# A change to a kernel

A Trainium2 kernel in raw Bass. Each change is traced through the code before it is run; then its result is given, and at the end why.

## The inputs

From the reference program:

~~~python
D_MODEL = 1024
BATCH = 1
SEQ = 1024
DEPTH = 1
DEC_BATCH = 8
DEC_SEQ = 4
PAST_LEN = 8192
PAGE_SIZE = 128
DN_HEADS = 8
DN_HEAD_DIM = 64
DN_WIDTH = DN_HEADS * DN_HEAD_DIM
QKV_DIM = 3 * DN_WIDTH
CONV_W = 4
DN_CHUNK = 64
S5_GROUP_CH = 16
S5_WIDTH = D_MODEL // 2
S5_GROUPS = S5_WIDTH // S5_GROUP_CH
S5_STATE = 64
IN_COLS = QKV_DIM + DN_WIDTH + 2 * DN_HEADS + S5_WIDTH + 2 * D_MODEL
MOE_GROUPS = 4
EXPERTS_PER_GROUP = 8
N_EXPERTS = MOE_GROUPS * EXPERTS_PER_GROUP
TOP_K = 2
EXPERT_FF = 256
RMS_EPS = 1e-6
L2_EPS = 1e-6
kernel_name = 'hybrid_gdn_s5_hmoe_step'
~~~

The reference program's inputs, by name, type and shape:

~~~text
x_prompt: float32 [1, 1024, 1024]
x_sample: float32 [8, 4, 1024]
state_conv: float32 [1, 8, 3, 1536]
state_delta: float32 [1, 8, 8, 64, 64]
state_ssm_re: float32 [1, 8, 32, 64]
state_ssm_im: float32 [1, 8, 32, 64]
norm_mix_w: float32 [1, 1024]
w_in: float32 [1, 1024, 4624]
conv_w: float32 [1, 4, 1536]
a_log: float32 [1, 8]
dt_bias: float32 [1, 8]
head_norm_w: float32 [1, 64]
w_a_up: float32 [1, 512, 1024]
s5_lambda_re: float32 [1, 32, 64]
s5_lambda_im: float32 [1, 32, 64]
s5_log_step: float32 [1, 32]
s5_b_re: float32 [1, 32, 64, 16]
s5_b_im: float32 [1, 32, 64, 16]
s5_c_re: float32 [1, 32, 16, 64]
s5_c_im: float32 [1, 32, 16, 64]
s5_d: float32 [1, 512]
w_glu: float32 [1, 512, 512]
w_b_up: float32 [1, 512, 1024]
w_o: float32 [1, 1024, 1024]
norm_ffn_w: float32 [1, 1024]
w_router_coarse: float32 [1, 1024, 4]
w_router_fine: float32 [1, 1024, 32]
w_expert_up: float32 [1, 32, 1024, 512]
w_expert_down: float32 [1, 32, 256, 1024]
norm_final_w: float32 [1024]
~~~

## The kernel

This version passes the check below. Parts that the changes do not touch are left out, as marked.

~~~python
from contextlib import ExitStack
import concourse.bass as bass
from concourse import mybir
F32 = mybir.dt.float32
I32 = mybir.dt.int32
ALU = mybir.AluOpType
ACT = mybir.ActivationFunctionType
AX = mybir.AxisListType.X
D = 1024
SEQ = 1024
NB, TS = 8, 4
NS = NB * TS
NT = SEQ + NS
KD = D // 128
TT_ = (NT + 127) // 128
# ... lines 16 to 26 left out
L = 8
K5 = SEQ // L
KS = K5 + NB
NG, EG = 4, 8
E = NG * EG
FF = 256
EPS = 1e-6
NTILE = (2 * NT + E * 127) // 128
# ... lines 35 to 50 left out
def hybrid_step(nc, x_p, x_s, st_conv, st_delta, st_re, st_im, norm_mix, w_in, conv_w, a_log, dt_bias, head_norm,
# ... lines 52 to 55 left out
    with ctx:
# ... lines 57 to 74 left out
        h2_d = dram("h2_d", (NT, D))
        x_d = dram("x_d", (E * 128, D))
        idx_d = dram("idx_d", (NTILE * 128, 1))
        y_d = dram("y_d", (NTILE * 128, D))
# ... lines 79 to 89 left out
        arena = sb("arena", [128, ARENA])
        def at(off, *dims):
            n = 1
            for d in dims:
                n *= d
            v = arena[:, off:off + n]
            if len(dims) == 2:
                return v.rearrange("p (a b) -> p a b", a=dims[0])
            if len(dims) == 3:
                return v.rearrange("p (a b c) -> p a b c", a=dims[0], b=dims[1])
            return v
# ... lines 101 to 106 left out
        R = STG + 2 * L * KS
        xt = [at(R + i * D, D) for i in range(TT_)]
        xsq = at(R + TT_ * D, D)
        scale_of = [at(R + (TT_ + 1) * D + 128 * i, 128) for i in range(2)]
# ... lines 111 to 175 left out
        r += HP * NT
        KN, VN = at(r, HP, NC_, C), at(r + 4096, HP, NC_, C)
        r += 8192
        NA = at(r, C, C)
        PRo = r + 4096
        PR = at(PRo, 2048)
        gc_row = at(ARENA - 1124, SEQ)
        TP = at(r + 6144, C, C)
        S2 = [at(r + 6144 + i * 512, HP, 128) for i in range(2)]
        TB_ORDER = (3, 0, 1, 2)
        NAb = at(r, 2 * (HC * C + HC)).rearrange("p (s x) -> p s x", s=2)
        TPb = at(r + 6144, 2 * (HC * C + HC)).rearrange("p (s x) -> p s x", s=2)
        TB = [at(o, NC_, 128) for o in (r, r + 2048, r + 4096, R + 6400)]
        Td = [at(o, 8, 128) for o in (r + 14336, r + 6144)]
        NAz = [at(r + 7168 + i * 1024, 8, 128) for i in range(2)]
        QTm = [at(r + 9216 + i * 512, 512) for i in range(2)]
        r += 10240
        KQ = at(r, HP, NC_, C)
        G0, G1, chunk_on = at(r, NT), at(r + NT, NT), at(r + 2 * NT, SEQ)
        r += 4096
        assert r <= ARENA, (r, ARENA)
        W_O = at(0, KD, D)
        WAU = at(WR, 4, D)
        MIX = at(R, KD, NT)
        q = R + 8448 + HP * NT
        WBU = at(q, 4, D)
        x1 = at(q, TT_, D)
        GT = [[at(q + 9216 + (2 * i + j) * NT, NT) for j in range(2)] for i in range(2)]
        ZT = [at(q + 9216 + 4 * NT, NT), at(q + 9216 + 5 * NT, NT)]
        SQ2, RN2 = [at(R + i * NT, NT) for i in range(2)], [at(R + (2 + i) * NT, NT) for i in range(2)]
        OSN = at(ARENA - 1124, HP, 128)
        Y2 = at(q + 8192 + 10240, 4, NT)
        assert q + 18432 + 4 * NT <= ARENA
        NWE = 3
        WU = [at(i * 6144, KD, 2 * FF) for i in range(NWE)]
        WD = [at(i * 6144 + 4096, 2, D) for i in range(NWE)]
        q2 = NWE * 6144
        xg = [at(q2 + i * D, D) for i in range(2)]
        xgT = [at(q2 + 2048 + i * D, KD, 128) for i in range(2)]
        yo = [at(q2 + 4096 + i * D, D) for i in range(2)]
        gact = [at(q2 + 6144 + i * FF, FF) for i in range(2)]
        hact = [at(q2 + 6656 + i * FF, FF) for i in range(2)]
        hactT = [at(q2 + 7168 + i * 256, 2, 128) for i in range(2)]
        assert q2 + 7680 <= q
        JF = at(2 * TT_ * D, D)
        q += 9216
        h2T = [at(q + i * D, KD, 128) for i in range(2)]
        WRr = at(q + 2048, KD, 36)
# ... lines 224 to 232 stand in the diff
        q += D
        off = [q]
        def small(*dims):
            n = 1
            for d in dims:
                n *= d
            off[0] += n
            return at(off[0] - n, *dims)
        lg, lf = small(TT_, NG), small(TT_, NG, EG)
        m4, p4, ohg, sc4 = small(TT_), small(TT_), small(TT_, NG), small(TT_, NG)
        fs, fm, oh8, sc8 = small(TT_, EG), small(TT_, EG), [small(TT_, EG) for _ in range(2)], small(TT_, EG)
        m8, w12, e2 = [small(TT_) for _ in range(2)], [small(TT_) for _ in range(2)], small(TT_)
        E12 = [small(TT_, NG, EG) for _ in range(2)]
        Mt, Pfx, slot, sc32 = small(TT_, E), small(TT_, E), small(TT_, E), small(TT_, E)
        tot, tiles, incl, before, cnt, e_slot = [small(E) for _ in range(6)]
        zero = sb("zero", [128, 128])
        te_i = sb("te_i", [1, NTILE + 1], I32)
        NOV = NTILE - E
        SKIP = 8192.0
        pos, y_pos = small(2, TT_), small(TT_)
# ... lines 253 to 258 stand in the diff
        N1 = sb("N1", [128, 4, HP, NC_])
        gcP = sb("gcP", [128, 2, C])
        dlB = sb("dlB", [128, HP, NC_])
        abp = sb("abp", [H, 4])
        VS = sb("VS", [128, 3, TS, NB])
        CV = sb("CV", [128, 2, 3 + 3 * NB])
        st = sb("st", [128, 8])
        P = ctx.enter_context(nc.psum_tensor("P", [128, 8, 512], F32))
        s_const = sem("s_const")
        s_par = sem("s_par")
        s_par2 = sem("s_par2")
        s_xsq = sem("s_xsq")
        s_xs = sem("s_xs")
        s_w = [sem(f"s_wr{i}") for i in range(NWR)]
        s_job = sem("s_job")
        s_jev = sem("s_jev")
        s_6 = sem("s_6")
        s_6f = sem("s_6f")
        s_7 = sem("s_7")
        s_7f = sem("s_7f")
        s_dve = sem("s_dve")
        s_act = sem("s_act")
        s_stg = [sem("s_stg0"), sem("s_stg1")]
        s_ud = sem("s_ud")
        s_U = sem("s_U")
        s_disc = sem("s_disc")
        s_disca = sem("s_disca")
        s_P7 = sem("s_P7")
        s_Wp = sem("s_Wp")
        s_HB = sem("s_HB")
        s_y5 = sem("s_y5")
        s_ygd = sem("s_ygd")
        s_ygT = sem("s_ygT")
        s_gl = sem("s_gl")
        s_y2 = [sem("s_y2a"), sem("s_y2b")]
        s_fin = sem("s_fin")
        s_ctz = sem("s_ctz")
        s_CT = sem("s_CT")
        s_gla = sem("s_gla")
        s_glu = sem("s_glu")
        s_gluo = sem("s_gluo")
        s_out = sem("s_out")
        s_free = sem("s_free")
        s_abp = sem("s_abp")
        s_ab = sem("s_ab")
        s_ab2 = sem("s_ab2")
        s_gcd = sem("s_gcd")
        s_pairm = sem("s_pairm")
        s_pair = sem("s_pair")
# ... lines 308 to 340 left out
        s_rf = sem("s_rf")
        s_sm = sem("s_sm")
        s_o2 = sem("s_o2")
        s_os = sem("s_os")
        s_wau = sem("s_wau")
        s_wbu = sem("s_wbu")
        s_gt = [sem("s_gt0"), sem("s_gt1")]
        s_ya = sem("s_ya")
        s_yf = sem("s_yf")
        s_mix = sem("s_mix")
        s_wo = sem("s_wo")
        s_xr = [sem("s_xr0"), sem("s_xr1")]
        s_x = [sem(f"s_xt{i}") for i in range(3)] + s_z + s_gt + s_xr
        s_wb = sem("s_wb")
        s_wt = sem("s_wt")
        s_x1 = sem("s_x1")
        s_sq3 = sem("s_sq3")
        s_h2 = sem("s_h2")
        s_h2d = [sem("s_h2d0"), sem("s_h2d1")]
        s_h2s = [s_ygd, s_U]
        H2S = [16 * L * 4, 16 * L]
        s_io = sem("s_io")
        s_ex = sem("s_ex")
        s_exa = sem("s_exa")
        s_M = sem("s_M")
        s_pos = sem("s_pos")
        s_zid = sem("s_zid")
        s_sct = sem("s_sct")
        s_idn = sem("s_idn")
        s_idx = sem("s_idx")
        s_te = sem("s_te")
        s_yz = sem("s_yz")
        s_wd = [sem(f"s_wd{i}") for i in range(NWE)]
        s_xg = [sem("s_xg0"), sem("s_xg1")]
        s_up = sem("s_up")
        s_ga = sem("s_ga")
        s_ha = sem("s_ha")
        s_dn = sem("s_dn")
        s_yoa = sem("s_yoa")
        s_yov = sem("s_yov")
        s_yod = [sem("s_yod0"), sem("s_yod1")]
        s_yg = [sem(f"s_yg{i}") for i in range(3)]
        s_acc = sem("s_acc")
        s_sqf = sem("s_sqf")
        s_yout = sem("s_yout")
        s_yst = [sem("s_yst0"), sem("s_yst1")]
        s_wf = sem("s_wf")
        s_out4 = s_yst + [s_wo, s_wf]
        STORED = (0, 0, 16, 16)
# ... lines 390 to 395 stand in the diff
        s_qsd = [sem("s_qsd0"), sem("s_qsd1")]
        s_inv = sem("s_inv")
        s_na = sem("s_na")
        s_naz = [sem("s_naz0"), sem("s_naz1")]
        s_db = sem("s_db")
        s_dr = sem("s_dr")
        s_kzz = sem("s_kzz")
        s_vs = sem("s_vs")
        s_px = sem("s_px")
        s_cvo = [sem("s_cvo0"), sem("s_cvo1")]
        N7_X = 3 + 4 + L + 6
        N7_Y = GA // 2
        N_CONST = 16
        COL_Z, COL_AB = QKV, QKV + DN
        COL_U = COL_AB + 2 * H
        COL_G = COL_U + SW
        JOBS = [("u", j) for j in range(4)] + [("z", j) for j in range(4)] + [("g", j) for j in range(8)]
        N_JOBS_S5 = len(JOBS)
        J_W, J_Y = 5, 12
        AB = len(JOBS)
        JOBS += [("ab", 0)] + [(kind, 0) for kind in "qkv"] + [(kind, hp) for hp in range(1, HP) for kind in "qk"]
        JOBS += [("v", hp) for hp in range(1, HP)]
        N_JOBS_QKV = len(JOBS)
        JOBS += [("g", 8 + j) for j in range(8)]
        N_JOBS = len(JOBS)
        QSTEPS = range(AB, N_JOBS_QKV + 2)
        def job_col(kind, j):
            return {"u": COL_U, "z": COL_Z, "g": COL_G, "q": 0, "k": DN, "v": 2 * DN}[kind] + 128 * j
        def w_count(n):
            return 16 * (n // NWR + 1 + (n >= AB and n % NWR == AB % NWR))
        def up_count(i):
            return w_count(max(n for n in range(N_JOBS) if n % NWR == i % NWE)) + 16 * (i // NWE + 1)
        def post1(m):
            return JOBS[m] if AB < m < N_JOBS_QKV else None
        def f_tile(m):
            kind, hp = JOBS[m]
            return {"q": 0, "k": HP, "v": 2 * HP}[kind] + hp
# ... lines 433 to 438 stand in the diff
            return P[:, 2 * (p // 2):2 * (p // 2) + 2, :]
        w_view = w_in[0].rearrange("(k p) n -> p k n", p=128)
        def QK_COUNT(m):
            return sum(kind != "v" for kind, _ in JOBS[AB + 1:m + 1])
        def KZ_COUNT(m):
            return sum(kind != "q" for kind, _ in JOBS[AB + 1:m + 1])
        n7_scan = N7_X + N7_Y + 1 + 12 + sum({"q": 1 + 1, "k": 1 + 2 + 2 + 1, "v": 1 + 2 + 1}[k] for k, _ in
                                       JOBS[AB + 1:N_JOBS_QKV]) + 2 * HP
        def N7_R(i):
            return n7_scan + NC_ + i + 1
        def expert_tiles(eng, run):
            run(0, E)
            eng.wait_ge(s_te, 1)
            count = eng.value_load(te_i[0:1, NTILE:NTILE + 1], min_val=0, max_val=NTILE)
            for lo in range(E, NTILE, TGROUP):
                with eng.If(count > lo):
                    run(lo, lo + TGROUP)
        X_PARTS, Z_PARTS = 4, 8
        EARLY = NWE
        sent = {}
        block = ctx.enter_context(nc.Block())
        @block.gpsimd
        def _(pool):
            link = Count(pool, s_const)
            link(pool.memset(shift_id[:], 0.0))
            link(pool.affine_select(out=shift_id[:], in_=shift_id[:], compare_op=ALU.not_equal, fill=1.0, base=0,
                                    pattern=[[-1, 128 + (L - 1) * GC]], channel_multiplier=1))
            link(pool.memset(cst[:, 0:1], EPS))
            link(pool.memset(cst[:, 1:2], PI / 2))
            link(pool.memset(cst[:, 2:3], 1.0))
            link(pool.memset(head_ones[:], 0.0))
            link(pool.memset(head_ones[0:64, 0:64], 1.0))
            link(pool.memset(head_ones[64:128, 64:128], 1.0))
            link(pool.memset(head_sel[:], 0.0))
            link(pool.affine_select(out=head_sel[:], in_=head_sel[:], compare_op=ALU.not_equal, fill=1.0, base=0,
                                    pattern=[[-2, HP], [-1, 2], [0, 64]], channel_multiplier=1))
            link(pool.memset(later[:], 1.0))
            link(pool.affine_select(out=later[:], in_=later[:], compare_op=ALU.is_ge, fill=0.0, base=-1,
                                    pattern=[[1, 128]], channel_multiplier=-1))
            link(pool.memset(ones[:], 1.0))
            link(pool.memset(zero[:], 0.0))
            pool.sem_inc(s_yz, 1)
            for b in range(2):
                link(pool.memset(stage[b].rearrange("p (s k) -> p s k", s=L)[:, 0:L - TS, K5:KS], 0.0))
            pl = Count(pool, s_pool)
            pool.wait_ge(s_HB, 1)
            for d in range(2):
                pl(pool.memset(Hz[d], 0.0))
# ... lines 487 to 519 left out
                    pl(pool.memset(ring[b], 0.0))
            pool.sem_inc(s_rings, 1)
            for c in range(NC_):
                for ring, src, q, used in ((KB, KN, 1, s_wT), (VB, VN, 0, s_vu), (KDr, KN, 2, s_ou)):
                    if c >= 2:
                        pool.wait_ge(used, c - 1)
                    for b in range(2):
                        h = slice(64 * b, 64 * b + 64)
                        ins = pool.tensor_tensor(ring[c % 2][h, :, h], src[h, :, c, :],
                                                 N1[h, q, :, c].unsqueeze(2).broadcast_to([64, HP, 64]), ALU.mult)
                        if b == 0:
                            pl(ins)
                    ins.then_inc(s_kb, 1)
                    pool.wait_ge(s_kb, 3 * c + 1 + (KB, VB, KDr).index(ring))
            pool.wait_ge(s_mix, 1)
            pl(pool.iota(tok_i[:], pattern=[[128, TT_]], base=0, channel_multiplier=1))
            pl(pool.iota(des_i[:], pattern=[[1, NTILE]], base=0, channel_multiplier=0))
            pl(pool.memset(idx_n[:], 0.0))
            pool.sem_inc(s_io, 1)
            pool.wait_ge(s_yz, 1 + 16 * (X_PARTS + Z_PARTS))
            for i in range(TT_):
                n = rows(i)
                pool.wait_ge(s_h2, i + 1)
                pool.wait_ge(s_pos, i + 1)
                for j in range(2):
                    pool.indirect_dma_start(x_d, bass.IndirectOffsetOnAxis(pos_i[0:n, j, i:i + 1], 0), h2[i % 2][0:n, :],
                                            None, bounds_check=E * 128 - 1, oob_is_err=False).then_inc(s_h2d[i % 2], 16)
            for b in range(2):
                pool.wait_ge(s_h2d[b], 32 * ((TT_ + 1 - b) // 2))
            def further_rows():
                pool.wait_ge(s_zid, 16)
                for b in range(2):
                    pool.wait_ge(s_h2s[b], H2S[b] + 16 * ((TT_ + 1 - b) // 2))
                for i in range(TT_):
                    n = rows(i)
                    for j in range(2):
                        pool.indirect_dma_start(idx_d, bass.IndirectOffsetOnAxis(ypos_i[0:n, j, i:i + 1], 0),
                                                tokf[0:n, i:i + 1], None).then_inc(s_sct, 16)
                pool.wait_ge(s_idx, 1)
            def run(lo, hi):
                if lo == E:
                    further_rows()
                for i in range(lo, hi):
                    if i >= 2:
                        pool.wait_ge(s_xgT7, i - 1)
                        pool.wait_ge(s_xgT6, i - 1)
                    if i < E:
                        pool.dma_start(xg[i % 2], x_d[128 * i:128 * i + 128, :]).then_inc(s_xg[i % 2], 16)
# ... lines 568 to 576 stand in the diff
                    pool.wait_ge(s_job, N_JOBS + (p - GDEPTH) // 2 + 1)
# ... lines 578 to 586 stand in the diff
            def bank6():
                if n6[0]:
                    pe.wait_ge(s_6f, n6[0])
                n6[0] += 1
                return P[:, 6, :]
            def bank7():
                if n7[0]:
                    pe.wait_ge(s_7f, n7[0])
                n7[0] += 1
                return P[:, 7, :]
            def job(n, between=None):
                pe.wait_ge(s_w[n % NWR], w_count(n))
                if n >= 2:
                    pe.wait_ge(s_jev, n - 1)
                if post1(n - 2) and JOBS[n - 2][0] != "v":
                    pe.wait_ge(s_ssr, QK_COUNT(n - 2))
                b = NBK * (n % 2)
                w = wring[n % NWR]
                p = 64 if JOBS[n][0] == "ab" else 128
                for k in range(KD):
                    f, l = k == 0, k == KD - 1
                    for j in range(NBK):
                        m = pe.matmul(P[0:p, b + j, 0:TBK], w[:, k, 0:p], hT[:, k, TBK * j:TBK * j + TBK], start=f, stop=l)
                    if l:
                        m.then_inc(s_job, 1)
                    if between:
                        between(k)
            pe.wait_ge(s_const, 2)
            pe.wait_ge(s_par, 16 * 5)
            pe.transpose(bank6()[:, 0:65], PARN[0:65, :], ident[0:65, 0:65]).then_inc(s_6, 1)
            def first_job(j, k0):
                if (j, k0) == (0, 0):
                    pe.wait_ge(s_w[0], w_count(0))
                for k in range(k0, k0 + 4):
                    m = pe.matmul(P[:, j, 0:TBK], wring[0][:, k, :], hT[:, k, TBK * j:TBK * j + TBK], start=k == 0,
                                  stop=k == KD - 1)
                if (j, k0) == (NBK - 1, 4):
                    m.then_inc(s_job, 1)
            for i in range(TT_):
                n = rows(i)
                b = 6 - 2 * (i % 2)
                pe.wait_ge(s_xs, i + 1)
                pe.wait_ge(s_6f, max(i, 1))
                for k in range(KD):
                    m = pe.matmul(P[:, b + k // 4, 128 * (k % 4):128 * (k % 4) + n], xt[i][0:n, 128 * k:128 * k + 128],
                                  scale_of[i % 2][0:n, 0:n], start=True, stop=True)
                m.then_inc(s_6, 1)
                if i in (4, 5):
# ... lines 635 to 751 left out
            def samples(m):
                pe.wait_ge(s_vs, m - AB)
                pe.transpose(bank7()[0:NS, 0:128], VS[:, "qkv".index(JOBS[m][0])].rearrange("p t n -> p (t n)"),
# ... lines 755 to 930 left out
            def router(i):
# ... lines 932 to 934 left out
                for k in range(KD):
                    m = pe.matmul(bank[0:n, 0:NG + E], h2T[i % 2][:, k, 0:n], WRr[:, k, :], start=k == 0, stop=k == KD - 1)
                m.then_inc(s_6, 1)
            def places(i):
                pe.wait_ge(s_M, i + 1)
                bank = bank6()
                m = pe.matmul(bank[:, 0:E], later[:], Mt[:, i, :], start=True, stop=i == 0)
                if i > 0:
                    m = pe.matmul(bank[:, 0:E], ones[:], Pfx[:, i, :], start=False, stop=True)
                if i == TT_ - 1:
                    m = pe.matmul(bank[:, E:2 * E], ones[:], tot, start=True, stop=True)
# ... lines 946 to 972 left out
                                         ident)
                    m.then_inc(s_b, 1)
            def down(i):
                pe.wait_ge(s_hat, i + 1)
                pe.wait_ge(s_wd[i % NWE], 16 * (i // NWE + 1))
                if i >= 2:
                    pe.wait_ge(s_yoa, i - 1)
                    pe.wait_ge(s_yov, i - 1)
                b = 2 + 2 * (i % 2)
                for o in range(2):
                    for k in range(2):
                        m = pe.matmul(P[:, b + o, :], hactT[i % 2][:, k, :], WD[i % NWE][:, k, 512 * o:512 * o + 512],
                                      start=k == 0, stop=k == 1)
                m.then_inc(s_dn, 1)
            def run(lo, hi):
                if lo == E:
                    pe.wait_ge(s_idn, 16)
                    pe.transpose(bank6()[:, 0:NTILE], idx_n[:], ident[0:NTILE, 0:NTILE]).then_inc(s_6, 1)
                gathered(lo)
                for i in range(lo, hi):
                    pe.wait_ge(s_w[i % NWE], up_count(i))
                    pe.wait_ge(s_xgT6, i + 1)
                    pe.wait_ge(s_xgT7, i + 1)
                    if i >= 2:
                        pe.wait_ge(s_ha, i - 1)
                    for k in range(KD):
                        m = pe.matmul(P[:, i % 2, :], xgT[i % 2][:, k, :], WU[i % NWE][:, k, :], start=k == 0,
                                      stop=k == KD - 1)
                    m.then_inc(s_up, 1)
                    if i + 1 < hi:
                        gathered(i + 1)
                    if i > lo:
                        down(i - 1)
                    pe.wait_ge(s_ha, i + 1)
                    bank = bank6()
                    for k in range(2):
                        m = pe.transpose(bank[:, 128 * k:128 * k + 128], hact[i % 2][:, 128 * k:128 * k + 128], ident)
                    m.then_inc(s_6, 1)
                down(hi - 1)
                pe.wait_ge(s_yoa, hi)
                pe.wait_ge(s_yov, hi)
            expert_tiles(pe, run)
            pe.wait_ge(s_mix, 2)
            for p, i in enumerate(ORDER):
                if not summed_by_pe(p):
                    continue
                for o in range(2):
                    pe.matmul(bank_sum(p)[:, o, :], ident, x1[:, i, 512 * o:512 * o + 512], start=True, stop=False)
# ... lines 1021 to 1027 stand in the diff
        def _(dve):
            link = Count(dve, s_dve)
            n6 = [0]
            def bank6():
                n6[0] += 1
                dve.wait_ge(s_6, n6[0])
                return P[:, 6, :]
            def read6(ins):
                ins.then_inc(s_6f, 1)
                dve.wait_ge(s_6f, n6[0])
            for d in range(2):
                link(dve.memset(CTp[d], 0.0))
            dve.sem_inc(s_ctz, 1)
            read6(dve.tensor_copy(par[:], bank6()[:, 0:65]))
            def h_tile(i):
                n = rows(i)
                b = 6 - 2 * (i % 2)
                v = P[:, b:b + 2, :].rearrange("p a (k t) -> p (a k) t", k=4)[:, :, 0:n]
                dve.wait_ge(s_6, 2 + i)
                dve.tensor_tensor(hT[:, :, 128 * i:128 * i + n], v,
                                  par[:, W_MIX:W_MIX + KD].unsqueeze(2).broadcast_to([128, KD, n]),
                                  ALU.mult).then_inc(s_6f, 1)
                dve.wait_ge(s_6f, 2 + i)
            dve.wait_ge(s_const, 2)
            for i in range(TT_):
                n = rows(i)
                a = 4 * (i % 2)
                dve.wait_ge(s_xsq, 2 * (i + 1))
                link(dve.reciprocal(st[0:n, a + 3:a + 4], st[0:n, a + 2:a + 3]))
                dve.tensor_scalar(scale_of[i % 2][0:n, 0:n], ident[0:n, 0:n], st[0:n, a + 3:a + 4], None,
                                  ALU.mult).then_inc(s_xs, 1)
                dve.wait_ge(s_xs, i + 1)
                if i >= 1:
                    h_tile(i - 1)
            h_tile(TT_ - 1)
            n6[0] = 1 + TT_
            q = [SM[0:GA, i, :] for i in range(12)]
            lr, li = LAM[0:GA, 0, :], LAM[0:GA, 1, :]
            dve.wait_ge(s_par2, 16 * (11 + 2 * GA))
            dve.wait_ge(s_disca, 1)
            dtb = LAM[0:GA, 2, 0:2].unsqueeze(2).broadcast_to([GA, 2, 64])
            v2 = lambda t: t.rearrange("p (b s) -> p b s", b=2)
            link(dve.tensor_tensor(v2(q[0]), v2(lr), dtb, ALU.mult))
            link(dve.tensor_tensor(v2(q[1]), v2(li), dtb, ALU.mult))
            link(dve.tensor_scalar(q[2], q[1], 1 / (2 * PI), MAGIC, ALU.mult, ALU.add))
            link(dve.tensor_scalar(q[2], q[2], MAGIC, None, ALU.subtract))
            for part in (6.28125, 0.0019350051879882812, 3.0199159819567e-07):
                link(dve.scalar_tensor_tensor(q[1], q[2], -part, q[1], ALU.mult, ALU.add))
            link(dve.tensor_scalar(q[1], q[1], 3.1415925, -3.1415925, ALU.min, ALU.max))
# ... lines 1077 to 1108 left out
            small = (sq[:, 2, :], sq[:, 3, :])
            link(dve.memset(Pw[0][:, 0, :], 1.0))
            link(dve.memset(Pw[1][:, 0, :], 0.0))
            for j in range(L):
                cmul([Pw[d][:, j + 1, :] for d in range(2)], [Pw[d][:, j, :] for d in range(2)], ab, small)
# ... lines 1114 to 1126 left out
            cmul(un[1], un[0], un[0], small)
            cmul(un[2], un[1], un[1], small)
            cmul(un[1], un[2], un[2], small)
# ... lines 1130 to 1132 left out
            def powers(m):
# ... lines 1134 to 1138 left out
                if 2 * m < K5:
                    cmul(nxt, cur, cur, small)
# ... lines 1141 to 1262 left out
            def invert(lo, hi):
# ... lines 1264 to 1269 left out
                for i in range(lo, hi):
# ... lines 1271 to 1425 left out
            def router(i):
# ... lines 1427 to 1430 left out
                read6(dve.tensor_copy(lf[0:n, i].rearrange("p a b -> p (a b)"), bk[0:n, NG:NG + E]))
# ... lines 1432 to 1434 left out
            link(dve.tensor_scalar(desf, tilef[:, 0:EG], -1.0, float(EG), ALU.mult, ALU.add))
            link(dve.tensor_scalar(e_slot, tilef[:, 0:E], 128.0, None, ALU.mult))
# ... lines 1437 to 1441 left out
            def choose(i):
# ... lines 1443 to 1445 left out
                first_largest(group, lg[:, i, :], m4[:, c], sc4[:, i, :], e2[:, c], NG)
# ... lines 1447 to 1449 left out
                first_largest(oh8[0][:, i, :], fs[:, i, :], m8[0][:, c], sc8[:, i, :], e2[:, c], EG)
                link(dve.scalar_tensor_tensor(fm[:, i, :], oh8[0][:, i, :], -1e30, fs[:, i, :], ALU.mult, ALU.add))
                link(dve.tensor_reduce(m8[1][:, c], fm[:, i, :], AX, ALU.max))
                first_largest(oh8[1][:, i, :], fm[:, i, :], m8[1][:, c], sc8[:, i, :], e2[:, c], EG)
# ... lines 1454 to 1463 left out
            def places(i):
                bk = bank6()
                link(dve.tensor_scalar(sc32[:, 0, :], bk[:, 0:E], 128.0, SKIP, ALU.is_ge, ALU.mult))
                ins = dve.tensor_tensor(slot[:, i, :], bk[:, 0:E], e_slot, ALU.add)
                if i < TT_ - 1:
                    read6(ins)
                else:
                    link(ins)
                    read6(dve.tensor_copy(cnt, bk[:, E:2 * E]))
# ... lines 1473 to 1479 left out
            for i in range(TT_):
# ... lines 1481 to 1496 left out
                if i >= 2:
                    dve.wait_ge(s_h2d[i % 2], 32 * (i // 2))
                    dve.wait_ge(s_h2s[i % 2], H2S[i % 2] + 16 * (i // 2))
                    dve.wait_ge(s_7, N7_R(i - 2))
                dve.scalar_tensor_tensor(h2[i % 2][0:n, :], x1[0:n, i, :], st[0:n, a + 3:a + 4], WB[0:n, :], ALU.mult,
                                         ALU.mult).then_inc(s_h2, 1)
            places(TT_ - 2)
            router(TT_ - 1)
            choose(TT_ - 1)
            places(TT_ - 1)
            bc = lambda t, n: t.unsqueeze(2).broadcast_to([128, TT_, n])
            dve.tensor_tensor(sc4, lg, bc(m4, NG), ALU.subtract).then_inc(s_ex, 1)
            dve.tensor_tensor(m8[1], m8[1], m8[0], ALU.subtract).then_inc(s_ex, 1)
            dve.wait_ge(s_ex, 2)
            def mixing_weights():
                dve.wait_ge(s_exa, 2)
                link(dve.tensor_reduce(p4, sc4, AX, ALU.add))
                link(dve.tensor_scalar(e2, m8[1], 1.0, None, ALU.add))
                link(dve.tensor_tensor(p4, p4, e2, ALU.mult))
                link(dve.reciprocal(w12[0], p4))
                link(dve.tensor_tensor(w12[1], w12[0], m8[1], ALU.mult))
            def further_tiles():
                link(dve.tensor_scalar(tiles, cnt, 1 / 128, 63.5 / 128, ALU.mult, ALU.add))
                link(dve.tensor_scalar(tiles, tiles, MAGIC, MAGIC, ALU.add, ALU.subtract))
                link(dve.tensor_scalar(tiles, tiles, 1.0, 0.0, ALU.subtract, ALU.max))
                link(dve.tensor_tensor_scan(incl, ones[:, 0:E], tiles, 0.0, ALU.mult, ALU.add))
                link(dve.tensor_tensor(before, incl, tiles, ALU.subtract))
            def owners(h):
                nt = NOV // 2
                t = slice(nt * h, nt * h + nt)
                done = sc32[0:1, 0:nt, :]
                link(dve.tensor_tensor(done, incl[0:1].unsqueeze(1).broadcast_to([1, nt, E]),
                                       tilef[0:1, t].unsqueeze(2).broadcast_to([1, nt, E]), ALU.is_le))
                link(dve.tensor_reduce(o_te[0:1, t], done, AX, ALU.add))
            def tile_table():
                link(dve.tensor_scalar(o_te[0:1], o_te[0:1], float(E - 1), None, ALU.min))
                link(dve.tensor_copy(te_i[:, E:NTILE], o_te[0:1]))
                link(dve.tensor_scalar(incl, incl, float(E), None, ALU.add))
                link(dve.tensor_copy(te_i[:, NTILE:NTILE + 1], incl[0:1, E - 1:E]))
                link(dve.tensor_scalar(before, before, 128.0, 128.0 * (E - 1), ALU.mult, ALU.add))
            def result_rows(j):
                e_of = lambda v: v.unsqueeze(1).broadcast_to([128, TT_, E])
                link(dve.tensor_tensor(sc32, g(E12[j]), e_of(e_slot), ALU.mult))
                link(dve.tensor_reduce(e2, sc32, AX, ALU.add))
                link(dve.tensor_tensor(sc32, g(E12[j]), e_of(before), ALU.mult))
                link(dve.tensor_reduce(y_pos, sc32, AX, ALU.add))
                link(dve.tensor_tensor(y_pos, y_pos, e2, ALU.subtract))
                link(dve.tensor_scalar(y_pos, y_pos, SKIP, None, ALU.subtract))
# ... lines 1545 to 1550 stand in the diff
                    dve.wait_ge(s_up, i - 1)
                dve.tensor_copy(xgT[i % 2][:, 0:4].rearrange("p a b -> p (a b)"), bk).then_inc(s_xgT6, 1)
                dve.wait_ge(s_xgT6, i + 1)
                dve.sem_inc(s_6f, 1)
            def down(i):
                dve.wait_ge(s_dn, i + 1)
                if i >= 2:
                    dve.wait_ge(s_yod[i % 2], 16 * (i // 2))
                dve.tensor_copy(yo[i % 2][:, 512:1024], P[:, 3 + 2 * (i % 2), :]).then_inc(s_yov, 1)
            def run(lo, hi):
                if lo == E:
                    read6(dve.tensor_copy(idx_i[:], bank6()[:, 0:NTILE]))
                    dve.sem_inc(s_idx, 1)
                gathered(lo)
                for i in range(lo, hi):
                    if i + 1 < hi:
                        gathered(i + 1)
                    dve.wait_ge(s_ga, i + 1)
                    dve.tensor_tensor(hact[i % 2], gact[i % 2], P[:, i % 2, FF:2 * FF], ALU.mult).then_inc(s_ha, 1)
                    if i == 1:
                        mixing_weights()
                        further_tiles()
                    if i == 2:
                        owners(0)
                        owners(1)
                        tile_table()
                    if i in (3, 4):
                        result_rows(i - 3)
                    if i == 4:
                        dve.sem_inc(s_te, 1)
                    if i == 6:
                        for p in range(1, TT_, 2):
                            for j in range(2):
                                m = dve.tensor_scalar(DG[:, 2 * (p // 2) + j, :], ident, w12[j][:, ORDER[p]:ORDER[p] + 1], None,
                                                      ALU.mult)
                        m.then_inc(s_mix, 1)
                    if i > lo:
                        down(i - 1)
                    bk = bank6()
                    dve.tensor_copy(hactT[i % 2].rearrange("p a b -> p (a b)"), bk[:, 0:2 * 128]).then_inc(s_hat, 1)
                    dve.wait_ge(s_hat, i + 1)
                    dve.sem_inc(s_6f, 1)
                down(hi - 1)
            expert_tiles(dve, run)
            dve.wait_ge(s_wf, 16)
            def combine(p):
                i = ORDER[p]
# ... lines 1598 to 1605 stand in the diff
                n = rows(i)
                a = 4 * (p % 2)
                dve.wait_ge(s_sqf, 2 * (p + 1))
                link(dve.reciprocal(st[0:n, a + 3:a + 4], st[0:n, a + 2:a + 3]))
                if p >= 4:
                    dve.wait_ge(s_out4[p % 4], STORED[p % 4] + 16 * (p // 4))
                o = bank_sum(p).rearrange("p a b -> p (a b)") if summed_by_pe(p) else x1[0:n, i, :]
                dve.scalar_tensor_tensor(yout[p % 4][0:n], o, st[0:n, a + 3:a + 4], WF[0:n, :], ALU.mult,
                                         ALU.mult).then_inc(s_yout, 1)
            for p in range(0, TT_, 2):
                combine(p)
                if p > 0:
                    normed(p - 1)
                normed(p)
        @block.scalar
        def _(act):
            link = Count(act, s_act)
            n7 = [0]
            nstg = [0]
            pending = [[], []]
            def bank7():
                n7[0] += 1
                act.wait_ge(s_7, n7[0])
                return P[:, 7, :]
            def read7(ins):
                ins.then_inc(s_7f, 1)
                act.wait_ge(s_7f, n7[0])
            def stage_free():
                for sm, value in pending[nstg[0] % 2]:
                    act.wait_ge(sm, value)
                pending[nstg[0] % 2] = []
                return stage[nstg[0] % 2]
            def send(sems, *copies):
                b = nstg[0] % 2
                for dst, src in copies:
                    act.dma_start(dst, src).then_inc(sems[b], 16)
                    sent[sems[b]] = sent.get(sems[b], 0) + 16
                pending[b].append((sems[b], sent[sems[b]]))
                nstg[0] += 1
            def spill(dst, width):
                send(s_stg, (dst, stage[nstg[0] % 2][:, 0:width]))
            blocks3 = lambda v: v.rearrange("p (a b) -> p a b", a=NBK)
            def evacuate(n, func):
                act.wait_ge(s_job, n + 1)
                o = stage_free()
                b = NBK * (n % 2)
                act.activation(blocks3(o[:, 0:NT]), P[:, b:b + NBK, 0:TBK], func).then_inc(s_jev, 1)
                act.wait_ge(s_jev, n + 1)
# ... lines 1654 to 1661 left out
            for i in range(TT_):
# ... lines 1663 to 1669 left out
                act.activation(st[0:n, a + 2:a + 3], st[0:n, a:a + 1], ACT.Sqrt, scale=1.0 / D,
# ... lines 1671 to 1785 left out
            for n in QSTEPS:
# ... lines 1787 to 1809 left out
                if post1(m):
# ... lines 1811 to 1826 left out
                    act.activation(VS[:, "qkv".index(kind)].rearrange("p t n -> p n t"),
# ... lines 1828 to 1838 left out
                if post1(m):
# ... lines 1840 to 1842 left out
                    send(s_qsd, (qs_d["qkv".index(kind)].rearrange("t n f -> (t n) f")[:, 128 * hp:128 * hp + 128],
# ... lines 1844 to 1937 left out
            for i in range(TT_):
# ... lines 1939 to 1945 left out
                act.activation(junk[0:n, :], x1[0:n, i, :], ACT.Square, accum_out=st[0:n, a:a + 1]).then_inc(s_sq3, 1)
                act.wait_ge(s_sq3, 2 * i + 1)
                act.activation(st[0:n, a + 2:a + 3], st[0:n, a:a + 1], ACT.Sqrt, scale=1.0 / D,
# ... lines 1949 to 1961 left out
            def down(i):
                act.wait_ge(s_dn, i + 1)
                if i >= 2:
                    act.wait_ge(s_yod[i % 2], 16 * (i // 2))
# ... lines 1966 to 1968 left out
                act.dma_start(y_d[128 * i:128 * i + 128, :], yo[i % 2]).then_inc(s_yod[i % 2], 16)
            def run(lo, hi):
                gathered(lo)
                for i in range(lo, hi):
# ... lines 1973 to 1976 left out
                    if i + 1 < hi:
# ... lines 1978 to 1980 left out
                down(hi - 1)
            act.wait_ge(s_yz, 1 + 16 * (X_PARTS + Z_PARTS))
            expert_tiles(act, run)
            for p, i in enumerate(ORDER):
                n = rows(i)
                a = 4 * (p % 2)
                if summed_by_pe(p):
                    act.wait_ge(s_job, N_JOBS + p // 2 + 1)
                    o = bank_sum(p).rearrange("p a b -> p (a b)")
# ... lines 1990 to 1996 left out
                act.activation(st[0:n, a + 2:a + 3], st[0:n, a:a + 1], ACT.Sqrt, scale=1.0 / D,
                               bias=cst[0:n, 0:1]).then_inc(s_sqf, 1)
        @block.sync
        def _(sp):
# ... lines 2001 to 2037 left out
            def cleared(rows_, count):
                sp.wait_ge(s_yz, 1)
                sp.dma_start(rows_.rearrange("(p t) d -> p (t d)", p=128).rearrange("p (a b) -> p a b", b=128),
                             zero[:].unsqueeze(1).broadcast_to([128, count * D // 128 // 128, 128])).then_inc(s_yz, 16)
            for n in range(8, J_Y + 3):
                weights(n)
                if 9 <= n < 9 + X_PARTS:
                    part = E * 128 // X_PARTS
# ... lines 2046 to 2062 left out
            for n in range(N_JOBS_S5, N_JOBS_QKV):
# ... lines 2064 to 2067 left out
                if AB < n <= AB + Z_PARTS:
                    part = (NTILE - E) * 128 // Z_PARTS
                    first = 128 * E + part * (n - AB - 1)
                    cleared(y_d[first:first + part], part)
# ... lines 2072 to 2160 left out
            for i in range(TT_):
# ... lines 2162 to 2165 left out
                if i == 1:
                    sp.dma_start(WB, norm_ffn.broadcast_to([128, D])).then_inc(s_wb, 16)
                    sp.dma_start(WRr[:, :, 0:NG], w_rc[0].rearrange("(k p) n -> p k n", p=128)).then_inc(s_wb, 16)
                    sp.dma_start(WRr[:, :, NG:NG + E], w_rf[0].rearrange("(k p) n -> p k n", p=128)).then_inc(s_wb, 16)
                if i >= 1:
                    sp.wait_ge(s_h2, i)
                    sp.dma_start(h2_d[128 * i - 128:128 * i, :], h2[(i - 1) % 2]).then_inc(s_h2s[(i - 1) % 2], 16)
            sp.wait_ge(s_h2, TT_)
            sp.dma_start(h2_d[128 * (TT_ - 1):NT, :], h2[(TT_ - 1) % 2][0:rows(TT_ - 1), :]).then_inc(s_h2s[(TT_ - 1) % 2], 16)
            sp.dma_start(WF, norm_final.rearrange("(a d) -> a d", a=1).broadcast_to([128, D])).then_inc(s_wf, 16)
            sp.wait_ge(s_io, 1)
            sp.dma_start(idx_d.rearrange("(t p) a -> t (p a)", p=128), idx_n[:]).then_inc(s_zid, 16)
            def expert(i):
# ... lines 2179 to 2181 left out
                e = i if i < E else sp.value_load(te_i[0:1, i:i + 1], min_val=0, max_val=E - 1)
# ... lines 2183 to 2189 left out
            def run(lo, hi):
                if lo == E:
                    sp.wait_ge(s_sct, 16 * 2 * TT_)
                    sp.dma_start(idx_n[:], idx_d.rearrange("(t p) a -> t (p a)", p=128)).then_inc(s_idn, 16)
                for i in range(max(lo, EARLY), hi):
                    expert(i)
            expert_tiles(sp, run)
            for p, i in enumerate(ORDER):
                sp.wait_ge(s_yout, p + 1)
                dst = y_p[0, 128 * i:128 * i + 128, :] if i < 8 else y_s.rearrange("b t d -> (b t) d")
                sp.dma_start(dst, yout[p % 4][0:rows(i), :]).then_inc(s_out4[p % 4], 16)
# ... lines 2201 to 2208 left out
_OUTS = [(1, SEQ, D), (NB, TS, D), (1, 1, 3, QKV), (1, 1, H, DH, DH), (1, 1, G, P5), (1, 1, G, P5),
         (1, NB, 3, QKV), (1, NB, H, DH, DH), (1, NB, G, P5), (1, NB, G, P5)]
def kernel(**inputs):
# ... lines 2212 to 2224 left out
    return tuple(r.results[0][f"out_{i}_dram"] for i in range(len(_OUTS)))
~~~

## The check

Each version is built for the chip and then run in the instruction-level simulator with its race detector on. The run must end, and the outputs must be finite and agree with the reference within bounds. A version can fail by a data race, a semaphore race, a deadlock, NaN or inf, wrong values, a read of memory that it has not written, or a refusal by the build. The simulator fills memory that was never written with NaN and refuses most reads of bytes that still belong to an earlier tile.

## Change 1, to the kernel above

~~~diff
--- before.py
+++ after.py
@@ -224,9 +224,10 @@
         yg = [at(i * D, D) for i in range(2 * TT_)]
         xr = [at(q + 2336 + i * D, D) for i in range(2)]
         h2 = [at(q + 4384 + i * D, D) for i in range(2)]
-        yout = [at(q + 4384 + i * D, D) for i in range(4)]
+        yout = [at(6144 + i * D, D) for i in range(4)]
         DG = h2T[0]
-        junk = yout[2]
+        junk = at(q + 6432, D)
+        early_rows = [at(o, D) for o in (q + 1024,) + tuple(q + 2336 + i * D for i in range(6)) + (q + 9504,)]
         WF = at(q + 8480, D)
         q += 9504
         WB = at(q, D)
@@ -253,6 +254,7 @@
         pos_i, ypos_i, idx_i, tok_i, des_i = [small(n).bitcast(I32) for n in (2 * TT_, 2 * TT_, NTILE, TT_, NTILE)]
         pos_i = pos_i.rearrange("p (a b) -> p a b", a=2)
         ypos_i = ypos_i.rearrange("p (a b) -> p a b", a=2)
+        ylate_i = small(2 * TT_).bitcast(I32).rearrange("p (a b) -> p a b", a=2)
         tokf, desf, tilef, idx_n, o_te = small(TT_), small(EG), small(NTILE), small(128)[0:NTILE], small(NOV)
         assert off[0] <= ARENA, off[0]
         PX = sb("PX", [128, 4, 2, C])
@@ -390,6 +392,7 @@
         GDEPTH = 5
         s_yg5 = s_yg + s_h2d
         GATHERED = [0, 0, 0] + [32 * ((TT_ + 1 - b) // 2) for b in range(2)]
+        GATHERED[3] += 16 * 8
         s_hat = sem("s_hat")
         s_xgT6 = sem("s_xgT6")
         s_xgT7 = sem("s_xgT7")
@@ -433,6 +436,10 @@
         def rows(i):
             return min(128, NT - 128 * i)
         ORDER = [TT_ - 1] + list(range(TT_ - 1))
+        SOON = (2, 4, 6, 8)
+        CUT = 28
+        def rows_of(p, j):
+            return early_rows[2 * SOON.index(p) + j] if p in SOON else yg[2 * ORDER[p] + j]
         def summed_by_pe(p):
             return p % 2 == 1
         def bank_sum(p):
@@ -568,9 +575,19 @@
                     else:
                         pool.indirect_dma_start(xg[i % 2], None, h2_d, bass.IndirectOffsetOnAxis(idx_i[:, i:i + 1], 0)
                                                 ).then_inc(s_xg[i % 2], 16)
+                if hi == E:
+                    for b in range(2):
+                        pool.wait_ge(s_yod[b], 16 * CUT // 2)
+                        pool.wait_ge(s_h2s[b], H2S[b] + 16 * ((TT_ + 1 - b) // 2))
+                    for p in SOON:
+                        for j in range(2):
+                            pool.indirect_dma_start(rows_of(p, j), None, y_d,
+                                                    bass.IndirectOffsetOnAxis(ypos_i[:, j, ORDER[p]:ORDER[p] + 1], 0),
+                                                    bounds_check=CUT * 128 - 1, oob_is_err=False).then_inc(s_h2d[0], 16)
                 for b in range(2):
                     pool.wait_ge(s_yod[b], 16 * hi // 2)
             expert_tiles(pool, run)
+            pool.wait_ge(s_h2d[0], GATHERED[3])
             for p, i in enumerate(ORDER):
                 n = rows(i)
                 if p >= GDEPTH and summed_by_pe(p - GDEPTH):
@@ -578,9 +595,15 @@
                 elif p >= GDEPTH:
                     pool.wait_ge(s_acc, (p - GDEPTH) // 2 + 1)
                 for j in range(2):
-                    pool.indirect_dma_start(yg[2 * i + j][0:n], None, y_d,
-                                            bass.IndirectOffsetOnAxis(ypos_i[0:n, j, i:i + 1], 0)
-                                            ).then_inc(s_yg5[p % GDEPTH], 16)
+                    if p in SOON:
+                        pool.indirect_dma_start(rows_of(p, j), None, y_d,
+                                                bass.IndirectOffsetOnAxis(ylate_i[:, j, i:i + 1], 0),
+                                                bounds_check=NTILE * 128 - 1, oob_is_err=False
+                                                ).then_inc(s_yg5[p % GDEPTH], 16)
+                    else:
+                        pool.indirect_dma_start(rows_of(p, j)[0:n], None, y_d,
+                                                bass.IndirectOffsetOnAxis(ypos_i[0:n, j, i:i + 1], 0)
+                                                ).then_inc(s_yg5[p % GDEPTH], 16)
         @block.tensor
         def _(pe):
             n6, n7 = [0], [0]
@@ -1021,7 +1044,7 @@
                 pe.wait_ge(s_yg5[p % GDEPTH], GATHERED[p % GDEPTH] + 32 * (p // GDEPTH + 1))
                 for j in range(2):
                     for o in range(2):
-                        m = pe.matmul(bank_sum(p)[:, o, :], DG[:, 2 * (p // 2) + j, :], yg[2 * i + j][:, 512 * o:512 * o + 512],
+                        m = pe.matmul(bank_sum(p)[:, o, :], DG[:, 2 * (p // 2) + j, :], rows_of(p, j)[:, 512 * o:512 * o + 512],
                                       start=False, stop=j == 1)
                 m.then_inc(s_job, 1)
         @block.vector
@@ -1545,6 +1568,9 @@
                 link(dve.scalar_tensor_tensor(y_pos, pos[:, j, :], SKIP, y_pos, ALU.is_ge, ALU.mult))
                 link(dve.tensor_tensor(y_pos, y_pos, pos[:, j, :], ALU.add))
                 link(dve.tensor_copy(ypos_i[:, j, :], y_pos))
+                link(dve.tensor_scalar(e2, y_pos, float(CUT * 128), SKIP, ALU.is_lt, ALU.mult))
+                link(dve.tensor_tensor(y_pos, y_pos, e2, ALU.add))
+                link(dve.tensor_copy(ylate_i[:, j, :], y_pos))
             def gathered(i):
                 bk = bank6()
                 if i >= 2:
@@ -1598,8 +1624,8 @@
                 n = rows(i)
                 dve.wait_ge(s_yg5[p % GDEPTH], GATHERED[p % GDEPTH] + 32 * (p // GDEPTH + 1))
                 o = x1[0:n, i, :]
-                link(dve.scalar_tensor_tensor(o, yg[2 * i][0:n], w12[0][0:n, i:i + 1], o, ALU.mult, ALU.add))
-                dve.scalar_tensor_tensor(o, yg[2 * i + 1][0:n], w12[1][0:n, i:i + 1], o, ALU.mult,
+                link(dve.scalar_tensor_tensor(o, rows_of(p, 0)[0:n], w12[0][0:n, i:i + 1], o, ALU.mult, ALU.add))
+                dve.scalar_tensor_tensor(o, rows_of(p, 1)[0:n], w12[1][0:n, i:i + 1], o, ALU.mult,
                                          ALU.add).then_inc(s_acc, 1)
             def normed(p):
                 i = ORDER[p]
~~~

### Trace

1. The diff, in order.
   - The arena hunk moves `yout` to columns 6144 to 10240 and pins `junk` at `q + 6432`. It also makes eight `early_rows` buffers: `q+1024`, six from `q+2336`, and `q+9504`.
   - `ylate_i` is a new small int table of 2·9 columns.
   - `GATHERED[3]` grows by 16·8.
   - `SOON` and `rows_of` choose which buffer a gathered result lands in; `CUT` bounds the rows that the early gather takes.
   - Pool gets an early gather at `hi == E`, a wait on `s_h2d[0]`, and a split late gather.
   - PE and DVE read through `rows_of`.
   - `result_rows` computes `ylate_i`.

2. Sizes. NT = 1056, so `TT_` = 9. `NTILE = (2 * NT + E * 127) // 128` = 6176 // 128 = 48. `ORDER` = [8, 0, 1, 2, 3, 4, 5, 6, 7]. `SOON` = (2, 4, 6, 8) therefore holds tiles i = 1, 3, 5, 7, all of 128 rows. Odd p go through PE, even p through DVE.

3. Where do the early buffers lie? In columns relative to q:
   - h2T spans 0 to 2048, and `WRr` 288 columns to 2336.
   - xr spans 2336 to 4384, and h2 4384 to 6432.
   - The old yout[2] and yout[3] span 6432 to 8480.
   - WF spans 8480 to 9504, and WB 9504 to 10528.

   The eight buffers are h2T[1], xr[0], xr[1], h2[0], h2[1], 6432, 7456 and WB. None touches `DG = h2T[0]` or WF. `junk` stays at its old address, since `q + 4384 + 2 * D` is `q + 6432`. That address is also early_rows[5], for p = 6, j = 1. The printed writer of `junk` is the x1 square loop, which ends before the experts. The square's destination in the final phase is among the left-out lines, so no conclusion is drawn there.

4. Are the early buffers free when Pool gathers into them? The h2 buffers were read by scatters, for which Pool has already waited on `s_h2d[b]`. They were also read by stores to `h2_d`, for which the new `pool.wait_ge(s_h2s[b], ...)` waits. WB and h2T[1] were last read in the routing phase, before any expert result exists. The wait `s_yod[b] >= 16 * 28 // 2` = 224 needs tile 27 stored, which lies far behind that phase.

5. Is `ypos_i` ready? DVE writes it in `result_rows` at i = 3 and 4. DVE's own `down(27)` comes later in its stream, and PE reaches later tiles only through waits on DVE's `s_hat` and `s_yov`. Tile 27's store is behind that work, so the table is written.

6. Is 224 a sound count? Tiles 0 to 27 give 14 stores per parity, and 14·16 = 224. In `down(i)`, ACT and DVE first wait for `s_yod[i % 2] >= 16 * (i // 2)`, so only one store per semaphore is in flight. The Trainium skill says that shared counts in flight can mislead; here the serialisation excludes that.

7. Does every row land exactly once? Early: positions below 28·128 = 3584 pass `bounds_check=CUT * 128 - 1`, and the others are skipped. Late: positions below 3584 get +8192, which exceeds 6143 and is skipped; the others are fetched. The two sets are complementary, so no row is left unwritten. `pool.wait_ge(s_h2d[0], GATHERED[3])` stands before the late gathers, ordering the two writes to a buffer. Its value is 32·5 + 128 = 288, matching 160 from the five even-tile scatter pairs plus 8·16. Slot 3 then serves p = 3 at 320 and p = 8 at 352, which agrees with `GATHERED + 32 * (p // GDEPTH + 1)`.

8. Whether the simulator counts an early gather as reading all of `y_d` while ACT stores tiles 28 and up cannot be told from the printed lines. This stays open and is not relied on.

9. Next, the moved `yout`. `yg = [at(i * D, D) for i in range(2 * TT_)]`, so yg[k] starts at 1024k. `yout[i]` starts at 6144 + 1024i, so yout[0..3] are exactly yg[6], yg[7], yg[8], yg[9]. Which of these are still used? yg[6] and yg[7] belong to i = 3, p = 4, which is in `SOON`, so they are free. yg[8] and yg[9] belong to i = 4, p = 5. That p is odd and not in `SOON`, so `rows_of(5, j)` returns `yg[8 + j]`, which are yout[2] and yout[3].

10. Is the use of yg[8] ordered with yout[2]? Pool at p = 5 takes the `elif` branch, since p − GDEPTH = 0 is even: `pool.wait_ge(s_acc, 1)`. The gather then writes 8192 to 9216, and PE later reads it at p = 5 after its `s_yg5[0]` wait.
    - DVE's loop at p = 2 runs `combine(2)`, `normed(1)`, `normed(2)`. The last writes `yout[2 % 4]` at 8192 after `s_sqf >= 6`.
    - That count comes from ACT reaching p = 2, whose only inputs are the results of p ≤ 2.
    - The `s_out4` wait applies only for p ≥ 4, so nothing makes `normed(2)` wait for PE's p = 5.
    - Nothing makes Pool's p = 5 gather wait for `normed(2)` or its store.

11. Could PE's order close it? PE works through p = 1, 3, 5, and `normed(2)` needs at most p = 1 through ACT's in-order stream. `s_job` at N_JOBS + 3, the completion of p = 5, is not awaited before `normed(2)`. The same holds for yout[3]: `normed(3)` runs at loop p = 4 and overlaps yg[9]. The old address lay above q, clear of all yg.

12. Other places. Weight buffer WU[1], also at 6144, is read by PE expert matmuls, all of which precede DVE's last `down`, so `yout` does not disturb it. `w12` and DG indexing are unchanged. In `result_rows`, `e2` is overwritten only after its last read there (the subtraction); `mixing_weights` used it earlier at i = 1. The arena growth is 18 columns, and the total cannot be formed.

13. Weighing. The new tables, bounds and counts hold. The fault is the overlap of yout[2] and yout[3] with the p = 5 rows. Gather DMA and PE read on one side, DVE write and SP store on the other, have no semaphore between them on any schedule. The race detector should report this before values are compared; corrupted output is the second consequence.

Verdict before the run: it fails with a data race (chance of passing: 4 in 100).

### Result

The version failed with a data race.

~~~text
RaceCondition: Single-core race (core 0)
WRITE(arena) without proper synchronization with prior op WRITE(arena) that updates s_yg0 to 48, but this WRITE only waited on s_yg0 >= 32. The prior op is SDMA packets on SWDGE queue 0 (qPoolDynamic) engines 0,1,2,3,4,5,6,7,8,9,10,11,12,13,14,15 (#68 on engine 0).
Prior Instruction I-840 :  PL DMACopy out=[dt.float32@arena_set+8192:[[50020, 128], [1, 1024]]] in=[dt.float32@y_d_set:[[1024, 6144], [1, 1024]], dt.int32@arena_set+48900:[[50020, 128], [1, 1]], R[Pool_last_index_838]] queue=qPoolDynamic mode=Copy oob_is_err=True cce_op=AluOpType.bypass single_packet=False ant_dge_precooked=False  update:S[s_yg0]+=16
Current Instruction I-9210 : DVE TensorScalarPtr wait:S[s_dve]>=882 out=[dt.float32@arena_set+8192:[[50020, 128], [1, 1024]]] in=[dt.float32@arena_set+27392:[[50020, 128], [1, 1024]], dt.float32@st_set+3:[[8, 128], [1, 1]], dt.float32@arena_set+44064:[[50020, 128], [1, 1024]]] op0=AluOpType.mult reverse0=False op1=AluOpType.mult reverse1=False apply_transpose=False is_tensor_scalar_addr=False is_scalar_tensor_tensor=True is_tensor_tensor_scan=False negate_second_output=False  update:S[s_yout]++1
~~~

## Trying a fix

Steps 9 to 11 found this: I-840 is Pool's p = 5, j = 0 gather into yg[8], column 8192, raising `s_yg0` to 48; I-9210 is `normed(2)` writing yout[2] there. Both yout[2] and yout[3] need slots whose tiles are in `SOON`.

~~~diff
--- before.py
+++ after.py
@@ -225,5 +225,5 @@
         xr = [at(q + 2336 + i * D, D) for i in range(2)]
         h2 = [at(q + 4384 + i * D, D) for i in range(2)]
-        yout = [at(6144 + i * D, D) for i in range(4)]
+        yout = [yg[k] for k in (6, 7, 2, 3)]
         DG = h2T[0]
         junk = at(q + 6432, D)
~~~

Slots 2, 3, 6 and 7 belong to tiles 1 and 3, at p = 2 and 4, both in `SOON`; their rows go to `early_rows`, so no final gather touches the four output buffers. Columns 2048 to 4096 lie in WU[0], whose PE reads end before DVE's last `down`. No count or space total moves. The remaining risk is a left-out final-phase line that uses `junk`, now shared with an early row, or columns 2048 to 4096. Chance of passing: 87 in 100.

The patched version passed the check.

The pass confirms that the four slots are clear of the late gathers, and no left-out use of `junk` or columns 2048 to 4096 was reported; nothing was run on a chip. The patch cures the fault, adds no wait and keeps the whole change. "need slots whose tiles are in `SOON`" is too strong: any columns idle in the final phase would do.

## Why change 1 failed

The deciding rule, from the code and the message, is that a moved buffer may take columns that another engine's unfinished or later access still uses, here a gather and the reads of its rows, only where a wait orders the two. Before the change `yout` stood at `q + 4384`, column 39968, above `yg`, which ends at 18432, so address alone kept them apart. The Trainium skill's DMA page says data has landed only at the full semaphore count, so a chip could also corrupt rows or outputs (not run).

The trace in hindsight. Steps 9 and 10 decided it, and the message confirms the address and the 1024 columns. Recounted: 224, 160, 288, 320, 352, the `yg`, `yout` and `early_rows` offsets, and `s_sqf` at 6 all hold. The claim in steps 10 and 11 about what ACT needs before p = 2 leans partly on left-out ACT lines; the message fits it. The patched version keeps the early gather with all of `y_d` as its source and passes, so the doubt in step 8 led to no report. It also keeps `junk` on an early row, so the final square that step 3 left open caused no reported clash.

To carry over. When a buffer moves onto slots thought vacated by redirected gathers, list every slot index each remaining step still uses and compare column ranges with each element of the moved buffer. Then look for a wait that orders each overlapping pair.
